# A change to a kernel

A Trainium2 kernel in raw Bass. Each change is traced through the code before it is run; then its result is given, and at the end why.

## The inputs

From the reference program:

~~~python
D_MODEL = 1024
BATCH = 1
SEQ = 256
DEPTH = 2
HEAD_DIM = 64
MLA_HEADS = 8
MLA_Q_RANK = 192
MLA_KV_RANK = 128
MLA_NOPE = 64
MLA_ROPE = 32
MLA_V = 64
ROPE_THETA = 10000.0
FOX_HEADS = 8
DSA_HEADS = 8
IDX_HEADS = 8
IDX_DIM = 32
DSA_MAX_TOPK = 256
N_BRANCH = 3
BRANCH_WIDTH = MLA_HEADS * MLA_V
D_FF = 2816
CONV_WIDTH = 3
Q_BLOCK = 128
LN_EPS = 1e-5
RMS_EPS = 1e-6
DEEPNORM_ALPHA = (2 * DEPTH) ** 0.25
DEEPNORM_BETA = (8 * DEPTH) ** -0.25
SPLIT_SIZES = (
    MLA_Q_RANK, MLA_KV_RANK, MLA_ROPE,
    FOX_HEADS * HEAD_DIM, FOX_HEADS * HEAD_DIM, FOX_HEADS * HEAD_DIM, FOX_HEADS,
    DSA_HEADS * HEAD_DIM, HEAD_DIM, HEAD_DIM,
    IDX_HEADS * IDX_DIM, IDX_DIM, IDX_HEADS,
    N_BRANCH * D_MODEL,
)
D_IN = sum(SPLIT_SIZES)
kernel_name = 'hybrid_mla_fox_dsa_deepnorm'
_drawn_inputs = setup_inputs
def setup_inputs(seed: int = 0) -> dict:
    key = jax.random.key(seed)
    ks = jax.random.split(key, 20)
    f32 = jnp.float32
    nrm = lambda k, shape, scale: jax.random.normal(k, shape, f32) * scale
    x = nrm(ks[0], (BATCH, SEQ, D_MODEL), 1.0)
    start = jax.random.randint(ks[1], (BATCH, 1), 0, 1024, dtype=jnp.int32)
    positions = start + jnp.arange(SEQ, dtype=jnp.int32)[None, :]
    w_in = nrm(ks[2], (DEPTH, D_MODEL, D_IN), D_MODEL ** -0.5)
    b_gate = nrm(ks[3], (DEPTH, N_BRANCH, D_MODEL), 0.02)
    b_forget = 1.0 + 3.0 * jax.random.uniform(ks[4], (DEPTH, FOX_HEADS), f32)
    mla_q_norm = 1.0 + nrm(ks[5], (DEPTH, MLA_Q_RANK), 0.02)
    mla_kv_norm = 1.0 + nrm(ks[6], (DEPTH, MLA_KV_RANK), 0.02)
    mla_w_uq = nrm(ks[7], (DEPTH, MLA_Q_RANK, MLA_HEADS * (MLA_NOPE + MLA_ROPE)), MLA_Q_RANK ** -0.5)
    mla_w_ukv = nrm(ks[8], (DEPTH, MLA_KV_RANK, MLA_HEADS * (MLA_NOPE + MLA_V)), MLA_KV_RANK ** -0.5)
    w_branch = nrm(ks[9], (DEPTH, N_BRANCH, BRANCH_WIDTH, D_MODEL), DEEPNORM_BETA * BRANCH_WIDTH ** -0.5)
    w_out = nrm(ks[10], (DEPTH, D_MODEL, D_MODEL), DEEPNORM_BETA * D_MODEL ** -0.5)
    ln1_g = 1.0 + nrm(ks[11], (DEPTH, D_MODEL), 0.02)
    ln1_b = nrm(ks[12], (DEPTH, D_MODEL), 0.02)
    ffn_w_up = nrm(ks[13], (DEPTH, D_MODEL, 2 * D_FF), D_MODEL ** -0.5)
    ffn_conv_w = nrm(ks[14], (DEPTH, CONV_WIDTH, D_FF), CONV_WIDTH ** -0.5)
    ffn_conv_b = nrm(ks[15], (DEPTH, D_FF), 0.02)
    ffn_w_down = nrm(ks[16], (DEPTH, D_FF, D_MODEL), DEEPNORM_BETA * D_FF ** -0.5)
    ln2_g = 1.0 + nrm(ks[17], (DEPTH, D_MODEL), 0.02)
    ln2_b = nrm(ks[18], (DEPTH, D_MODEL), 0.02)
    return {'x': x, 'positions': positions, 'w_in': w_in, 'b_gate': b_gate, 'b_forget': b_forget,
            'mla_q_norm': mla_q_norm, 'mla_kv_norm': mla_kv_norm, 'mla_w_uq': mla_w_uq, 'mla_w_ukv': mla_w_ukv,
            'w_branch': w_branch, 'w_out': w_out, 'ln1_g': ln1_g, 'ln1_b': ln1_b,
            'ffn_w_up': ffn_w_up, 'ffn_conv_w': ffn_conv_w, 'ffn_conv_b': ffn_conv_b, 'ffn_w_down': ffn_w_down,
            'ln2_g': ln2_g, 'ln2_b': ln2_b}
def setup_inputs(seed=0):
    import zlib
    import numpy as np
    out = dict(_drawn_inputs(seed))
    spreads = {}
    factors = {'b_gate': 8.0, 'mla_q_norm': 8.0, 'mla_kv_norm': 8.0, 'ffn_conv_b': 8.0}
    for name, (base, spread) in spreads.items():
        noise = np.random.default_rng([zlib.crc32(name.encode()), seed]).standard_normal(out[name].shape)
        drawn = base * np.exp(spread * noise) if base else spread * noise
        out[name] = __import__('jax').numpy.asarray(drawn.astype(out[name].dtype))
    for name, factor in factors.items():
        out[name] = (out[name] * factor).astype(out[name].dtype)
    return out
~~~

## The kernel

This version passes the check below. Parts that the changes do not touch are left out, as marked.

~~~python
from contextlib import ExitStack
import numpy as np
import concourse.bass as bass
from concourse import mybir
F32 = mybir.dt.float32
# ... lines 6 to 11 stand in the diff
P = 128
T = 256
NT = T // P
DM = 1024
KD = DM // P
H = 8
NB = 3
HD = 64
ROPE = 32
# ... lines 21 to 38 left out
ZW = Z_IW + IH
PANEL = 2048
A_AT, FV_AT, FQ_AT, UQ_AT, FK_AT, KEYS_AT, IQ_AT, UKV_AT, SQ_AT = 0, 2, 4, 6, 7, 9, 10, 11, 12
GATE_AT = 14
BR_AT = GATE_AT + NB * KD // 2
# ... lines 44 to 50 left out
NHI, NLO = 4, 6
EARLY = (A_AT, A_AT + 1)
FIRST_SHIFT = 32
SKEWED = 4
UP_BY_TOKEN = 3
MASKED = 1e30
LOWEST = -3.0e38
TAKEN = -3.3e38
SLOTS = NB * H
PAIRS = SLOTS // 2
FOX, MLA, DSA = 0, 1, 2
# ... lines 62 to 67 stand in the diff
B_FEAT = (6, 7)
B_NOPE, B_ROPE = (0, 1), 2
B_VALUES = (2, 3)
B_TURNED_Q, B_TURNED_K = 5, 4
B_CUM = 4
B_INDEX = (0, 1, 2, 3)
B_PROJ = (4, 5, 7)
B_R = ((2, 3), (0, 1))
# ... lines 76 to 81 left out
FEATURE_NO = {p: sum(n for q, n in FEATURES if q < p) for p, _ in FEATURES}
FEATURE_TILES = sum(n for _, n in FEATURES)
BY_DVE = {FK_AT, FK_AT + 1, KEYS_AT}
PER = dict(
    weights_hi=NP, weights_lo=NP, panel_used=NP, first_hi=3, first_lo=3, third_hi=1, third_lo=1,
    x_ready_0=4, x_ready_1=4, x_turned=4 * NT, x_hi_ready=4 * NT, x_lo_ready=4 * NT,
    vectors_turned=1, vectors_ready=1, gate_bias_ready=1,
    tokens_product=2, tokens_even_ready=2, tokens_odd_ready=2,
    feature_product=7, features_by_act=10, features_by_dve=5,
    latent_squares=1, latent_rms=1, latents_normed=1, latents_turned=1, latents_scaled=1, latents_hi=1, latents_lo=1,
    mla_q_product=1, mla_q_ready=NT, rotations_ready=1, queries_rotated=1, rotated=1, mla_kv_product=2,
    mla_kv_even_ready=2, mla_kv_odd_ready=2,
    forget_logits_ready=1, forget_logs_ready=1, log_forgets_ready=1, decay_product=1, decay_ready=1,
    decay_masked=1,
# ... lines 96 to 102 stand in the diff
    residual_product=4, variances_ready=2 * NT, deviations_ready=2 * NT, up_tokens_product=UP_BY_TOKEN, up_tokens_ready=NT * UP_BY_TOKEN, up_turned=UP_BY_TOKEN,
    conv_first_tap=FT, conv_ready=FT, gelu_ready=FT, hidden_ready=FT, hidden_hi_ready=FT, hidden_lo_ready=FT,
)
def build_program(nc, x, positions, w_in, b_gate, b_forget, q_norm, kv_norm, w_uq, w_ukv, w_branch, w_out,
                  ln1_g, ln1_b, w_up, conv_w, conv_b, w_down, ln2_g, ln2_b, out):
    ctx = ExitStack()
    with ctx:
        def sb(name, shape, dt=F32):
            return ctx.enter_context(nc.sbuf_tensor(name, shape, dt))
        def sem(name):
            return ctx.enter_context(nc.semaphore(name))
# ... lines 114 to 162 left out
        s_gate_ready = sem("gate_ready")
        s_query_rope_turned = sem("query_rope_turned")
        s_key_rope_turned = sem("key_rope_turned")
        s_query_rope_ready = sem("query_rope_ready")
        s_key_rope_ready = sem("key_rope_ready")
        s_key_ropes_ready = sem("key_ropes_ready")
        s_scores_ready = sem("scores_ready")
        s_maxima_ready = sem("maxima_ready")
# ... lines 171 to 176 stand in the diff
        s_outputs_hi_ready = sem("outputs_hi_ready")
        s_outputs_lo_ready = sem("outputs_lo_ready")
        s_proj_product = sem("proj_product")
        s_proj_gated = sem("proj_gated")
        s_merged_added = sem("merged_added")
        s_merged_hi_ready = sem("merged_hi_ready")
        s_merged_lo_ready = sem("merged_lo_ready")
        s_residual_product = sem("residual_product")
# ... lines 185 to 195 left out
        loaded = [ctx.enter_context(nc.semaphore(f"w_loaded{i}")) for i in range(NLO + len(EARLY))]
        s_in = ctx.enter_context(nc.semaphore("inputs_loaded"))
        s_first_in = ctx.enter_context(nc.semaphore("first_quarter_loaded"))
# ... lines 199 to 208 left out
        def at(name, l, count):
            return l * PER[name] + count
# ... lines 211 to 229 left out
        ps = ctx.enter_context(nc.psum_tensor("ps", [P, 8, 512], F32))
        with ExitStack() as over:
            raw = over.enter_context(nc.sbuf_tensor("raw", [P, NLO, PANEL], F32))
        w_lo = sb("w_lo", [P, NLO, PANEL], F32R)
        w_hi = sb("w_hi", [P, NHI, PANEL], F32R)
        x_tok = sb("x_tok", [P, NT, DM])
        sb("beside_x", [P, PADS[0]])
        xt_hi = sb("xt_hi", [P, KD, T], F32R)
# ... lines 238 to 253 left out
        with ExitStack() as over:
            over.enter_context(nc.sbuf_tensor("beside_early", [P, 48], F32))
            early_hi = over.enter_context(nc.sbuf_tensor("early_hi", [P, 2, 4 * ZW], F32R))
# ... lines 257 to 262 left out
        def sized(stack):
            return lambda name, shape, dt=F32: stack.enter_context(nc.sbuf_tensor(name, shape, dt))
        with ExitStack() as att:
            sa = sized(att)
            z1 = sa("z1", [P, NT, ZW])
            gates_early = sa("gates_early", [P, SLOTS // 2, T])
            with ExitStack() as over:
                so = sized(over)
                rel_first = so("rel_first", [P, 4, T])
                rel_second = so("rel_second", [P, 4, 2 * T])
            gates_late = sa("gates_late", [P, SLOTS // 2, T])
            with ExitStack() as over:
# ... lines 275 to 281 stand in the diff
            with ExitStack() as over:
                so = sized(over)
                mg_hi = so("mg_hi", [P, KD, T], F32R)
                mg_lo = so("mg_lo", [P, KD, T], F32R)
            qm_t = sa("qm_t", [P, H, T])
            km_t = sa("km_t", [P, H, T])
            v_tok = sa("v_tok", [P, NT, H * HD])
            sa("beside_last", [P, PADS[3]])
            with ExitStack() as over:
                so = sized(over)
                ot_hi_last = so("ot_hi_last", [P, 4, T], F32R)
                ot_lo_last = so("ot_lo_last", [P, 4, T], F32R)
# ... lines 294 to 297 left out
            with ExitStack() as over:
                so = sized(over)
                pts_odd = so("pts_odd", [P, 2, 3 * P])
# ... lines 301 to 310 left out
            with ExitStack() as lat:
                sl = sized(lat)
# ... lines 313 to 315 left out
                with ExitStack() as over:
                    so = sized(over)
                    c_f = so("c_f", [P, 3, T])
                    cn = so("cn", [P, NT, QR + KVR])
# ... lines 320 to 323 left out
            with ExitStack() as heads:
                sh = sized(heads)
                prob = sh("prob", [P, 2, 2, 3 * P])
# ... lines 327 to 331 left out
        with ExitStack() as ffn:
            sf = sized(ffn)
# ... lines 334 to 349 left out
            with ExitStack() as over:
                early_raw = over.enter_context(nc.sbuf_tensor("early_raw", [P, 2, 4 * ZW], F32))
            early_lo = sf("early_lo", [P, 2, 4 * ZW], F32R)
        with ExitStack() as start:
            ss = sized(start)
# ... lines 355 to 362 left out
        SPAN = (slice(0, P), slice(P, 3 * P))
# ... lines 364 to 373 left out
        def panel_raw(l, p):
            if is_early(l, p):
                return early_raw[:, p - A_AT, :]
            return raw[:, slot_of(l, p, NLO), FIRST_SHIFT if p in EARLY else 0:]
        def panel_lo(l, p):
            if is_early(l, p):
                return early_lo[:, p - A_AT, :]
            return w_lo[:, slot_of(l, p, NLO), FIRST_SHIFT if p in EARLY else 0:]
        def panel_hi(l, p):
            if is_early(l, p):
                return early_hi[:, p - A_AT, :]
            return w_hi[:, slot_of(l, p, NHI), FIRST_SHIFT if p in EARLY else 0:]
        def turned(i):
            return pts_odd if i % 2 else pts_even
# ... lines 388 to 392 left out
        def column(w, c0, f):
            return w[:, c0 + f:c0 + f + 1] if isinstance(f, int) else w[:, bass.ds(f + c0, 1)]
        def tile_at(w, f):
            return w[:, f, :] if isinstance(f, int) else w[:, bass.ds(f, 1), :].rearrange("p a t -> p (a t)")
        def gate_at(u):
            half = gates_early if u < SLOTS // 2 else gates_late
            return half[:, u % (SLOTS // 2), :]
        def split_behind(l, p):
# ... lines 401 to 411 stand in the diff
            k = KD // 2
            return ((slice(None), slice(k * half, k * half + k), slice(P * t, P * t + P)),
                    ps[:, B_X[t][half], :].rearrange("p (k t) -> p k t", t=P))
        def by_head(w, n):
            return w.rearrange("p (h n) -> p h n", n=n)
        def plain_psum(a):
            return ps[HD * a:HD * a + HD, B_NOPE[0]:B_NOPE[1] + 1, :].rearrange("p b (j t) -> p (b j) t", j=2)
        def plain(w, a):
# ... lines 420 to 431 left out
        def loaded_count(l, p):
            return 16 * sum(loads(*divmod(g, NP)) for g in range(l * NP + p + 1)
                            if slot_of(*divmod(g, NP), NLO) == slot_of(l, p, NLO))
# ... lines 435 to 439 left out
        def halves(l, p):
# ... lines 441 to 474 left out
            if p < BR_AT:
                return cut(w_in, 0, KD, C_GATE + T * (p - GATE_AT), 256)
# ... lines 477 to 489 left out
        def first_panel(half):
            panel, rows, to = view(panel_raw(0, A_AT), 4, ZW), 256 * half, 0
            pieces = []
            for c, n in TOK_COLS:
                pieces.append((panel[:, 2 * half:2 * half + 2, to:to + n], weight_rows(w_in, 0, rows, 256, c, n)))
                to += n
            return pieces
# ... lines 497 to 506 left out
                return [(P, slice(0, H * QK)), (QR - P, slice(H * QK, 2 * H * QK))]
            if p == UKV_AT:
                return [(P, slice(0, 1024))]
            if p >= DOWN_AT:
                return [(P, slice(0, 512 * DOWN_K[(p - DOWN_AT) % len(DOWN_K)]))]
            return [(P, slice(0, PANEL))]
        block = ctx.enter_context(nc.Block())
        @block.sync
        def _(sp):
# ... lines 516 to 525 stand in the diff
            load_x(1, 0)
            load_x(0, 1)
            load_x(1, 1)
            big, more, values_in = halves(0, 1)[:3]
            sp.dma_start(*big).then_inc(s_third_in, 16)
            sp.dma_start(*values_in).then_inc(s_third_in, 16)
            sp.dma_start(*more).then_inc(loaded[slot_of(0, 1, NLO)], 16)
            for l in range(DEPTH):
                for p in range(NP):
                    if used_before(l, p, NLO):
# ... lines 536 to 541 stand in the diff
                    if t == 0:
                        sp.wait_ge(s_x_ready_0, normed(DEPTH, 0, half))
                    else:
                        sp.wait_ge(s_x_ready_1, normed(DEPTH, 0, half))
                    sp.dma_start(out[0, P * t:P * t + P, cols], x_tok[:, t, cols]).then_inc(s_out, 16)
            sp.wait_ge(s_out, 16 * 2 * NT)
        @block.tensor
        def _(pe):
            def product(dst, a_hi, a_lo, b_hi, b_lo, first, last):
                pe.matmul(dst, a_hi, b_hi, start=first, stop=False)
# ... lines 552 to 556 left out
            def token_half(l, p, t, k_of, nk, ncol, lhs, dst, first, last):
                whi, wlo = view(panel_hi(l, p), nk, ncol), view(panel_lo(l, p), nk, ncol)
                tok = slice(P * t, P * t + P)
                for k in range(nk):
                    ins = product(dst, lhs[0][:, k_of + k, tok], lhs[1][:, k_of + k, tok], whi[:, k, :], wlo[:, k, :],
                                  first and k == 0, last and k == nk - 1)
                return ins
            def by_token(l, p, k_of, nk, ncol, lhs, banks, first, last):
                pe.wait_ge(s_weights_lo, at("weights_lo", l, p + 1))
                for t in range(NT):
                    yield t, token_half(l, p, t, k_of, nk, ncol, lhs, ps[:, banks[t], 0:ncol], first, last)
            def one_token_first(l, panels, lhs, turn):
                for t in range(NT):
                    for n, (p, c, k_of, nk, first, last) in enumerate(panels):
# ... lines 571 to 578 left out
                        else:
                            ins = token_half(l, p, t, k_of, nk, 512, lhs, ps[:, B_R[c][t], :], first,
# ... lines 581 to 598 left out
            def keep_clock_up(bank, n):
                for _ in range(n):
# ... lines 601 to 617 left out
            def first_token_panel():
                whi, wlo = view(panel_hi(0, A_AT), 4, ZW), view(panel_lo(0, A_AT), 4, ZW)
                for t in range(NT):
                    pe.wait_ge(s_x_lo_ready, t + 1)
                    for k in range(4):
# ... lines 623 to 633 left out
                        ins = product(ps[:, B_TOK[0][t], 0:ZW], xt_hi[:, k, tok], xt_lo[:, k, tok], whi[:, k, :], wlo[:, k, :],
                                      k == 0, False)
                ins.then_inc(s_panel_used, 1)
            def second_token_panel():
                whi, wlo = view(panel_hi(0, A_AT + 1), 4, ZW), view(panel_lo(0, A_AT + 1), 4, ZW)
                for k in range(4):
# ... lines 640 to 643 left out
                    for t in range(NT):
# ... lines 645 to 647 left out
                        ins = product(ps[:, B_TOK[0][t], 0:ZW], xt_hi[:, 4 + k, tok], xt_lo[:, 4 + k, tok], whi[:, k, :],
# ... lines 649 to 652 left out
            def token_panel(l, chunk, half):
                if chunk == 0:
                    pe.wait_ge(s_x_lo_ready, at("x_lo_ready", l, 4))
                first, ncol = ((A_AT, ZW), (FV_AT, H * HD))[chunk]
                for t, ins in by_token(l, first + half, 4 * half, 4, ncol, (xt_hi, xt_lo), B_TOK[chunk], half == 0, half == 1):
# ... lines 658 to 660 left out
            def token_panel_half(l, t, chunk, half):
                first, ncol = ((A_AT, ZW), (FV_AT, H * HD))[chunk]
                if t == 0:
                    pe.wait_ge(s_weights_lo, at("weights_lo", l, first + half + 1))
                pe.wait_ge(s_x_lo_ready, at("x_lo_ready", l, 2 * t + half + 1))
                ins = token_half(l, first + half, t, 4 * half, 4, ncol, (xt_hi, xt_lo), ps[:, B_TOK[chunk][t], 0:ncol],
# ... lines 667 to 678 left out
            def feature_panel(l, p):
# ... lines 680 to 683 left out
                for i in range(n):
# ... lines 685 to 687 left out
                    for k in range(KD):
                        ins = product(feature_psum(p, i), whi[:, k, cols], wlo[:, k, cols], xt_hi[:, k, :], xt_lo[:, k, :],
# ... lines 690 to 737 left out
            def gate_tile(l, s):
                p = GATE_AT + s // 2
# ... lines 740 to 747 left out
                for k in range(KD):
                    ins = product(ps[:, B_GATE[s % 2], 0:T], whi[:, k, cols], wlo[:, k, cols],
                                  xt_hi[:, k, :], xt_lo[:, k, :], k == 0, k == KD - 1)
# ... lines 751 to 788 left out
            def scores(l, i):
# ... lines 790 to 799 left out
                        if b == MLA:
                            q, k = qm_t[0:QK, 2 * j + a, :], km_t[0:QK, 2 * j + a, :]
                        elif b == FOX:
                            q, k = spread_rows(fq_t, a)[:, j, :], spread_rows(fk_t, a)[:, j, :]
                        else:
                            q, k = spread_rows(sq_t, a)[:, j, :], spread_rows(sk_t, a)
                        ins = pe.matmul(ps[:, B_S[a], SPAN[t]], q[:, P * t:P * t + P], k[:, 0:P * (t + 1)],
                                        start=True, stop=True)
# ... lines 808 to 823 stand in the diff
                    b, j = divmod(i, 4)
                    dst = ps[:, B_O, T * (i % 2):T * (i % 2) + T]
                    for c, cols in ((0, slice(0, T)), (1, slice(T, 3 * P))):
                        for a in range(2):
                            h = 2 * j + a
                            if b == DSA:
                                v = z1[:, c, Z_SV:Z_SV + HD]
                            else:
                                v = (fv, v_tok)[b][:, c, HD * h:HD * h + HD]
                            ins = pe.matmul(dst[HD * a:HD * a + HD, P * c:T], v, turned(i)[:, a, cols], start=c == 0, stop=c == 1)
                ins.then_inc(s_pairs_output, 1)
            def branch_panel(l, q, tiles=range(4)):
# ... lines 836 to 839 left out
                for jj in tiles:
                    u = 8 * n + 4 * c + jj
                    if u < 2:
                        pe.wait_ge(s_gate_ready, at("gate_ready", l, SLOTS - 1 + u))
# ... lines 844 to 853 left out
            def ffn_up(l, f):
# ... lines 855 to 858 left out
                for i in range(2):
                    for k in range(KD):
                        cols = slice(P * i, P * i + P)
                        ins = product(ps[:, B_UP[f % len(B_UP)], T * i:T * i + T], whi[:, k, cols], wlo[:, k, cols],
                                      xt_hi[:, k, :], xt_lo[:, k, :], k == 0, k == KD - 1)
                ins.then_inc(s_panel_used, 1)
            def up_by_token(l, t, f, turn):
# ... lines 866 to 871 left out
                for k in range(KD):
# ... lines 873 to 876 left out
                    ins = product(ps[:, B_UP_TOK[f], 0:2 * P], xt_hi[:, k, tok], xt_lo[:, k, tok], whi[:, k, :], wlo[:, k, :],
# ... lines 878 to 880 left out
                else:
                    ins.then_inc(s_panel_used, 1)
                if turn:
                    turn_x(l, 1, 1, (1,))
            def turn_up(l, f):
                pe.wait_ge(s_up_tokens_ready, at("up_tokens_ready", l, UP_BY_TOKEN + f + 1))
                for i in range(2):
                    for t in range(NT):
# ... lines 889 to 898 stand in the diff
                    keep_clock_up(B_X[1][1], 8)
                    turn_x(l, 0, 0, (0,))
                    keep_clock_up(B_X[1][1], 20)
                    first_token_panel()
                    second_token_panel()
                    token_panel(l, 1, 0)
                    token_panel(l, 1, 1)
                    turn_vectors(l)
# ... lines 907 to 931 left out
                feature_panel(l, SQ_AT)
                index_logits(l, 0)
                feature_panel(l, SQ_AT + 1)
                index_logits(l, 1)
                for s in range(LAST_SLOT + 1):
                    if s < SLOTS:
                        gate_tile(l, s)
                    if SLOTS <= s:
# ... lines 940 to 954 stand in the diff
                    branch_panel(l, q)
                one_token_first(l, [(OUT_AT + i, i % 2, 4 * (i // 2), 4, i < 2, i >= 2) for i in range(4)], (mg_hi, mg_lo), 2)
                for f in range(UP_BY_TOKEN):
                    up_by_token(l, 0, f, f == UP_BY_TOKEN - 1)
                for f in range(UP_BY_TOKEN):
                    up_by_token(l, 1, f, False)
                turn_up(l, 0)
                turn_up(l, 1)
# ... lines 963 to 967 left out
                for c in range(2):
                    for g in range(ng if c == 0 else ng - SKEWED):
                        k0, nk = sum(DOWN_K[:g]), DOWN_K[g]
                        if c == 0:
                            pe.wait_ge(s_hidden_lo_ready, at("hidden_lo_ready", l, k0 + nk))
                        for t, ins in by_token(l, DOWN_AT + ng * c + g, k0, nk, 512, (ht_hi, ht_lo), B_R[c],
                                               g == 0, g == ng - 1):
                            if g == ng - 1 and t == 0:
                                ins.then_inc(s_residual_product, 1)
# ... lines 977 to 983 stand in the diff
                if l == DEPTH:
                    return
                act.wait_ge(loaded[slot_of(l, p, NLO)], loaded_count(l, p))
                if used_before(l, p, NHI):
                    act.wait_ge(s_panel_used, used_before(l, p, NHI))
                for n, cols in panel_extents(p):
                    ins = act.activation(panel_hi(l, p)[0:n, cols], panel_raw(l, p)[0:n, cols], ACT.Copy)
                ins.then_inc(s_weights_hi, 1)
            def x_hi(l, j, t, parts=range(2)):
                for half in parts:
                    act.wait_ge(s_x_turned, at("x_turned", l, x_order(l, j, t, half) + 1))
                    dst, src = x_half(t, half)
                    act.activation(xt_hi[dst], src, ACT.Copy).then_inc(s_x_hi_ready, 1)
# ... lines 997 to 1000 left out
            def features_out(l, p):
                dst, scale, at0 = {FQ_AT: (fq_t, -HD ** -0.5, 0), FQ_AT + 1: (fq_t, -HD ** -0.5, 2), IQ_AT: (iq_t, 1.0, 0),
                                   SQ_AT: (sq_t, -HD ** -0.5, 0), SQ_AT + 1: (sq_t, -HD ** -0.5, 2)}[p]
                first = {FQ_AT: 1, FQ_AT + 1: 2, IQ_AT: 5, SQ_AT: 6, SQ_AT + 1: 7}[p]
                for i in range(2):
                    if i == 0:
                        act.wait_ge(s_feature_product, at("feature_product", l, first))
# ... lines 1008 to 1031 left out
            def gate(l, s):
                if s % 2 == 1:
                    act.wait_ge(s_panel_used, at("panel_used", l, GATE_AT + s // 2 + 1))
# ... lines 1035 to 1038 left out
            def query_rope_out(l):
                act.wait_ge(s_query_rope_turned, at("query_rope_turned", l, 1))
                for r in range(4):
                    src = ps[ROPE * r:ROPE * r + ROPE, B_TURNED_Q, :].rearrange("p (g t) -> p g t", g=2)
                    ins = act.activation(qm_t[HD:QK, r:H:4, :], src, ACT.Copy)
                ins.then_inc(s_query_rope_ready, 1)
            def key_rope_out(l):
                act.wait_ge(s_key_rope_turned, at("key_rope_turned", l, 1))
                act.activation(km_t[HD:QK, 0, :], ps[0:ROPE, B_TURNED_K, 0:T], ACT.Copy).then_inc(s_key_rope_ready, 1)
            def softmax_exp(l, i, a):
                act.wait_ge(s_maxima_ready, at("maxima_ready", l, 2 * i + a + 1))
                for t in range(NT):
                    p = prob[:, i % 2, a, SPAN[t]]
                    ins = act.activation(p, p, ACT.Exp, scale=-1.0, bias=least[:, i % 2, a, t:t + 1],
# ... lines 1053 to 1059 stand in the diff
                act.activation(two_outputs(g)[0], ps[:, B_O, :].rearrange("p (i t) -> p i t", i=2),
                               ACT.Copy).then_inc(s_outputs_hi_ready, 1)
            def merged_hi(l, j):
                act.wait_ge(s_merged_added, at("merged_added", l, (NB - 2) * KD + j + 1))
                act.activation(mg_hi[:, j, :], merged[:, j, :], ACT.Copy, scale=0.5).then_inc(s_merged_hi_ready, 1)
            def deviation(l, j, t):
                act.wait_ge(s_variances_ready, at("variances_ready", l, NT * j + t + 1))
                act.activation(dev[:, t:t + 1], mv[:, t, 1:2], ACT.Sqrt, bias=eps[:, 0:1]).then_inc(s_deviations_ready, 1)
            def up_tokens_out(l, t, f):
# ... lines 1069 to 1080 left out
            def gelu(l, f, buf, first):
                act.wait_ge(s_conv_ready, at("conv_ready", l, f + 1))
                if not first:
# ... lines 1084 to 1088 left out
            def load_vectors(l):
                one = bass.ds(l, 1)
                for dst, src in (
# ... lines 1092 to 1098 left out
                ):
                    act.dma_start(dst, src).then_inc(s_vecs, 16)
# ... lines 1101 to 1104 left out
            for dst, src in first_panel(0)[2:]:
                act.dma_start(dst, src).then_inc(s_first_in, 16)
            act.wait_ge(s_setup, 1)
            act.activation(scratch[:, 0:1], eps[:, 0:1], ACT.Copy)
            for dst, src in first_panel(1)[2:]:
                act.dma_start(dst, src).then_inc(loaded[slot_of(0, 0, NLO)], 16)
            for dst, src in halves(0, 1)[3:]:
                act.dma_start(dst, src).then_inc(s_third_in, 16)
            for l in range(DEPTH):
                if l == 0:
                    for part, cols in enumerate(FIRST_PARTS):
                        if part == 1:
                            x_hi(l, 0, 0, (0,))
                        if part == 0:
                            act.wait_ge(s_first_in, 16 * len(TOK_COLS))
                        elif part == 1:
                            act.wait_ge(s_second_in, 16)
                        else:
                            act.wait_ge(loaded[slot_of(0, 0, NLO)], loaded_count(0, 0))
# ... lines 1124 to 1130 left out
                    for half, cols in enumerate(PANEL_HALVES):
                        if half == 0:
                            act.wait_ge(s_third_in, 16 * len(TOK_COLS))
                        else:
                            act.wait_ge(loaded[slot_of(0, 1, NLO)], loaded_count(0, 1))
# ... lines 1136 to 1146 left out
                for p in range(GATE_AT):
# ... lines 1148 to 1194 left out
                    if p == FV_AT + 1:
                        act.wait_ge(s_forget_logits_ready, at("forget_logits_ready", l, 1))
                        act.activation(fe[:], fe[:], ACT.Exp)
                        act.drain()
                        act.activation(fl[:], fe[:], ACT.Ln, bias=1.0).then_inc(s_forget_logs_ready, 1)
                features_out(l, SQ_AT + 1)
                index_relu(l, 1)
                split_hi(l, GATE_AT + 2)
# ... lines 1203 to 1213 stand in the diff
                    if s % 2 == 1 and s < SLOTS:
                        split_hi(l, GATE_AT + s // 2 + 3)
                    if s < SLOTS - 1:
                        gate(l, s)
                    if SLOTS <= s:
                        split_hi(l, BR_AT + s - SLOTS + 3)
                outputs_hi(l, PAIRS // 2 - 1)
                split_hi(l, OUT_AT)
# ... lines 1222 to 1280 left out
        def _(dve):
# ... lines 1282 to 1290 left out
            def x_lo(l, j, t, half):
                dve.wait_ge(s_x_hi_ready, at("x_hi_ready", l, x_order(l, j, t, half) + 1))
                dst, src = x_half(t, half)
                dve.tensor_tensor(xt_lo[dst], src, xt_hi[dst].bitcast(F32), ALU.subtract).then_inc(s_x_lo_ready, 1)
# ... lines 1295 to 1342 left out
            def rotate(first, second, c, s, tmp, out1, out2):
                for i, (a, b) in enumerate(((first, c), (second, s), (first, s), (second, c))):
# ... lines 1345 to 1373 left out
                dve.drain()
                dve.match_replace(ixw[:, SPAN[t]], top8[:], ixw[:, SPAN[t]], TAKEN)
            def selection(l):
                dve.drain()
                dve.tensor_scalar(selm[:], ixw[:], (LOWEST + TAKEN) / 2, MASKED, ALU.is_gt, ALU.mult)
                dve.drain()
                dve.tensor_tensor(selm[:], selm[:], mask3[:], ALU.add)
            def row_least(l, i):
# ... lines 1382 to 1388 stand in the diff
                    h = 2 * j + a
                    for t in range(NT):
                        src, dst = ps[:, B_S[a], SPAN[t]], prob[:, i % 2, a, SPAN[t]]
                        if b == DSA:
                            dve.scalar_tensor_tensor(dst, dist[:, t, 0:P * (t + 1)], 2.0 ** -(8 * (h + 1) / H), src,
                                                     ALU.mult, ALU.add)
                    if b == DSA:
                        dve.drain()
                    for t in range(NT):
                        src, dst = ps[:, B_S[a], SPAN[t]], prob[:, i % 2, a, SPAN[t]]
                        if b == DSA:
                            src = dst
# ... lines 1401 to 1404 left out
                        ins = dve.tensor_tensor_reduce(dst, src, more, 1.0, 3.0e38, ALU.add, ALU.min,
                                                       accum_out=least[:, i % 2, a, t:t + 1])
                    ins.then_inc(s_maxima_ready, 1)
            def normalise(l, i):
                dve.wait_ge(s_probs_ready, at("probs_ready", l, 2 * i + 2))
                dve.reciprocal(rinv[:, i % 2, :, :], rsum[:, i % 2, :, :])
                dve.drain()
                for a in range(2):
                    for t in range(NT):
                        p = prob[:, i % 2, a, SPAN[t]]
# ... lines 1415 to 1421 stand in the diff
                hi, lo = two_outputs(g)
                dve.tensor_tensor(lo, ps[:, B_O, :].rearrange("p (i t) -> p i t", i=2), hi.bitcast(F32),
                                  ALU.subtract).then_inc(s_outputs_lo_ready, 1)
            def merge(l, q, tiles=range(4)):
                n, c = divmod(q, 2)
                if q == 0 and 0 in tiles:
                    dve.wait_ge(s_gate_ready, at("gate_ready", l, SLOTS))
                for jj in tiles:
# ... lines 1430 to 1508 left out
            def hidden(l, f, buf, first):
                dve.wait_ge(s_gelu_ready, at("gelu_ready", l, f + 1))
                if not first:
# ... lines 1512 to 1525 left out
            for l in range(DEPTH):
# ... lines 1527 to 1555 left out
                for p in range(GATE_AT):
# ... lines 1557 to 1581 left out
                        dve.tensor_copy(plain(km_t, 1), plain_psum(1)).then_inc(s_mla_kv_odd_ready, 1)
                    if p == FV_AT + 1:
                        forget_logits(l)
                    if p == 4:
                        log_forget(l)
                    if p == FK_AT + 1:
                        rotate_keys(l)
                    if l == 0 and p == SQ_AT:
                        dve.wait_ge(s_setup, 2)
# ... lines 1591 to 1597 stand in the diff
                    if s % 2 == 0 and s < SLOTS:
                        split_lo(l, GATE_AT + s // 2 + 2)
# ... lines 1600 to 1606 stand in the diff
                        split_lo(l, BR_AT + 2)
                        merge(l, 0, (2,))
                        normalise(l, PAIRS - 1)
                        merge(l, 0, (3,))
                    if s == SLOTS + 1:
                        merge(l, 1, (0, 1))
                        probs_even_out(l, PAIRS - 1)
                        merge(l, 1, (2, 3))
                    if s == SLOTS + 2:
                        merge(l, 2)
                    if SLOTS <= s:
                        split_lo(l, BR_AT + s - SLOTS + 3)
# ... lines 1619 to 1624 left out
                outputs_lo(l, PAIRS // 2 - 1)
# ... lines 1626 to 1687 left out
        def _(pool):
            def positions_turned():
# ... lines 1690 to 1703 left out
                    pool.drain()
                    pool.tensor_tensor(ang[:], shift[:], ang[:], ALU.add)
                    pool.drain()
                pool.tensor_scalar(angc[:], ang[:], np.pi / 2, 1.0, ALU.add, ALU.mult)
                pool.drain()
                pool.tensor_scalar(turns[:], angc[:], np.pi, -2 * np.pi, ALU.is_gt, ALU.mult)
                pool.drain()
                pool.tensor_tensor(angc[:], angc[:], turns[:], ALU.add)
# ... lines 1712 to 1717 stand in the diff
            pool.wait_ge(s_pool, 1)
            pool.affine_select(out=ident[:], in_=ident[:], compare_op=ALU.not_equal, fill=1.0, base=0,
                               pattern=[[-1, P]], channel_multiplier=1).then_inc(s_pool, 1)
            pool.wait_ge(s_pool, 2)
            pool.tensor_copy(ident_b[:], ident[:]).then_inc(s_const, 1)
            for c in (0, 2):
                block_ = mask3[:, P * c:P * c + P]
                ins = pool.affine_select(out=block_, in_=block_, compare_op=ALU.is_ge, fill=MASKED, base=0,
# ... lines 1726 to 1732 left out
            for l in range(DEPTH):
# ... lines 1734 to 1740 left out
                for t in range(NT):
# ... lines 1742 to 1746 left out
                        if h == 0:
                            pool.tensor_scalar(ix[:, SPAN[t]], r, w, 1.0, ALU.mult, ALU.mult)
                        else:
                            pool.tensor_scalar(r, r, w, 1.0, ALU.mult, ALU.mult)
                    for h in range(1, IH):
                        r = rel[:, h % 4, keys * (h // 4):keys * (h // 4) + keys]
                        pool.drain()
                        pool.tensor_tensor(ix[:, SPAN[t]], ix[:, SPAN[t]], r, ALU.add)
# ... lines 1755 to 1760 stand in the diff
                        pool.wait_ge(s_merged_added, at("merged_added", l, u - 2 * KD + 1))
                    pool.tensor_tensor(merged[:, u % KD, :], merged[:, u % KD, :], gated[:, u % NGATED, :],
                                       ALU.add).then_inc(s_merged_added, 1)
    return nc
_ARGS = ["x", "positions", "w_in", "b_gate", "b_forget", "mla_q_norm", "mla_kv_norm", "mla_w_uq", "mla_w_ukv",
         "w_branch", "w_out", "ln1_g", "ln1_b", "ffn_w_up", "ffn_conv_w", "ffn_conv_b", "ffn_w_down", "ln2_g", "ln2_b"]
def kernel(**inputs):
    import concourse.bacc as bacc
# ... lines 1769 to 1775 left out
~~~

## The check

Each version is built for the chip and then run in the instruction-level simulator with its race detector on. The run must end, and the outputs must be finite and agree with the reference within bounds. A version can fail by a data race, a semaphore race, a deadlock, NaN or inf, wrong values, a read of memory that it has not written, or a refusal by the build. The simulator fills memory that was never written with NaN and refuses most reads of bytes that still belong to an earlier tile.

## Change 1, to the kernel above

~~~diff
--- before.py
+++ after.py
@@ -6,6 +6,7 @@
 F32R = mybir.dt.float32r
 BF16 = mybir.dt.bfloat16
 I32 = mybir.dt.int32
+U16 = mybir.dt.uint16
 ACT = mybir.ActivationFunctionType
 ALU = mybir.AluOpType
 AX = mybir.AxisListType
@@ -62,6 +63,8 @@
 W_BRANCH = (1, 0, 2)
 LAG_S, LAG_E, LAG_T, LAG_V = 1, 2, 3, 4
 LAST_SLOT = 2 * (PAIRS - 1) + LAG_V
+CROSSED = range(2, PAIRS - 2)
+LAG_X = 5
 B_S, B_PT, B_GATE, B_O, B_QK = (0, 1), (2, 3), (4, 5), 6, 7
 B_TOK = ((0, 1), (2, 3))
 B_LAT = (4, 5)
@@ -96,7 +99,8 @@
     index_product=NT, index_relu_ready=NT, index_masked=NT, selection_ready=1,
     gate_product=SLOTS // 2, gate_ready=SLOTS, query_rope_turned=1, key_rope_turned=1, query_rope_ready=1, key_rope_ready=1, key_ropes_ready=1,
     scores_ready=PAIRS, maxima_ready=SLOTS, probs_ready=SLOTS, probs_normed=SLOTS,
-    probs_turned=SLOTS, turned_even_ready=PAIRS, turned_odd_ready=PAIRS,
+    probs_turned=2 * (PAIRS - len(CROSSED)), turned_even_ready=PAIRS - len(CROSSED), turned_odd_ready=PAIRS - len(CROSSED),
+    probs_split=2 * len(CROSSED), probs_crossed=len(CROSSED), probs_joined=2 * len(CROSSED),
     pairs_output=PAIRS // 2, outputs_hi_ready=PAIRS // 2, outputs_lo_ready=PAIRS // 2,
     proj_product=NB * KD * 3 // 4, proj_gated=NB * KD, merged_added=(NB - 1) * KD, merged_hi_ready=KD,
     merged_lo_ready=KD,
@@ -171,6 +175,9 @@
         s_probs_ready = sem("probs_ready")
         s_probs_normed = sem("probs_normed")
         s_probs_turned = sem("probs_turned")
+        s_probs_split = sem("probs_split")
+        s_probs_crossed = [sem(f"probs_crossed_{a}") for a in range(2)]
+        s_probs_joined = sem("probs_joined")
         s_turned_even_ready = sem("turned_even_ready")
         s_turned_odd_ready = sem("turned_odd_ready")
         s_pairs_output = sem("pairs_output")
@@ -275,7 +282,13 @@
                 so = sized(over)
                 merged = so("merged", [P, KD, T])
                 gated = so("gated", [P, NGATED, T])
+            with ExitStack() as over:
+                so = sized(over)
+                prob_halves = so("prob_halves", [P, 2, 2, 3 * P], U16)
             fq_t = sa("fq_t", [P, 4, T])
+            with ExitStack() as over:
+                so = sized(over)
+                halves_crossed = so("halves_crossed", [P, 2, 6, P], U16)
             fk_t = sa("fk_t", [P, 4, T])
             fv = sa("fv", [P, NT, H * HD])
             sa("beside_merged", [P, PADS[2]])
@@ -401,11 +414,17 @@
             if l == 0:
                 return [p + 2] if p >= 1 else []
             return {0: [], 1: [4], 2: [5], 3: []}.get(p, [p + 2])
+        def crossed_before(i, a):
+            return 2 * (i - CROSSED.start) + a
+        def turned_no(i):
+            return i if i < CROSSED.start else i - len(CROSSED)
+        def values_slot(g):
+            return 4 * g + LAG_V + (3 if 2 * g in CROSSED else 2)
         def even_slot_pair(s, lag):
             i, odd = divmod(s - lag, 2)
             return [i] if not odd and 0 <= i < PAIRS else []
-        def fourth_slot_pairs(s, lag):
-            return [i // 2 for i in even_slot_pair(s, lag) if i % 2]
+        def values_in(s):
+            return [g for g in range(PAIRS // 2) if values_slot(g) == s]
         def spread_rows(w, a):
             return w[HD * a:HD * a + HD]
         def x_half(t, half):
@@ -516,10 +535,17 @@
             def load_x(t, half):
                 cols = slice(512 * half, 512 * half + 512)
                 sp.dma_start(x_tok[:, t, cols], x[0, P * t:P * t + P, cols]).then_inc(s_x_in[2 * half + t], 16)
+            def cross_probs(l, i):
+                for a in range(2):
+                    n = crossed_before(i, a)
+                    sp.wait_ge(s_probs_split, at("probs_split", l, n + 1))
+                    if l > 0 or n >= 2:
+                        sp.wait_ge(s_probs_joined, at("probs_joined", l, n - 1))
+                    sp.dma_start_transpose(halves_crossed[:, a], prob_halves[:, a].rearrange("p u k -> p (u k)")).then_inc(s_probs_crossed[a], 16)
             load_x(0, 0)
-            (dst, src), values_in = first_panel(0)[:2]
+            (dst, src), first_values_in = first_panel(0)[:2]
             sp.dma_start(dst[:, 0:1, :], src[:, 0:1, :]).then_inc(s_first_in, 16)
-            sp.dma_start(*values_in).then_inc(s_first_in, 16)
+            sp.dma_start(*first_values_in).then_inc(s_first_in, 16)
             sp.dma_start(dst[:, 1:2, :], src[:, 1:2, :]).then_inc(s_second_in, 16)
             for dst, src in first_panel(1)[:2]:
                 sp.dma_start(dst, src).then_inc(loaded[slot_of(0, 0, NLO)], 16)
@@ -536,6 +562,8 @@
                         sp.wait_ge(s_panel_used, used_before(l, p, NLO))
                     for dst, src in halves(l, p) if (l, p) not in ((0, 0), (0, 1)) else []:
                         sp.dma_start(dst, src).then_inc(loaded[slot_of(l, p, NLO)], 16)
+                    if p - GATE_AT - NLO in CROSSED:
+                        cross_probs(l, p - GATE_AT - NLO)
             for t in range(NT):
                 for half in range(2):
                     cols = slice(512 * half, 512 * half + 512)
@@ -808,16 +836,19 @@
                 ins.then_inc(s_scores_ready, 1)
             def turn_probs(l, i):
                 if i > 0:
-                    pe.wait_ge(s_turned_even_ready, at("turned_even_ready", l, i))
-                    pe.wait_ge(s_turned_odd_ready, at("turned_odd_ready", l, i))
+                    pe.wait_ge(s_turned_even_ready, at("turned_even_ready", l, turned_no(i)))
+                    pe.wait_ge(s_turned_odd_ready, at("turned_odd_ready", l, turned_no(i)))
                 for a in range(2):
                     pe.wait_ge(s_probs_normed, at("probs_normed", l, 2 * i + a + 1))
                     for c in range(3):
                         ins = pe.transpose(ps[:, B_PT[a], P * c:P * c + P], prob[:, i % 2, a, P * c:P * c + P], ident[:])
                     ins.then_inc(s_probs_turned, 1)
             def values(l, g):
-                pe.wait_ge(s_turned_even_ready, at("turned_even_ready", l, 2 * g + 2))
-                pe.wait_ge(s_turned_odd_ready, at("turned_odd_ready", l, 2 * g + 2))
+                if 2 * g in CROSSED:
+                    pe.wait_ge(s_probs_joined, at("probs_joined", l, crossed_before(2 * g + 2, 0)))
+                else:
+                    pe.wait_ge(s_turned_even_ready, at("turned_even_ready", l, turned_no(2 * g + 1) + 1))
+                    pe.wait_ge(s_turned_odd_ready, at("turned_odd_ready", l, turned_no(2 * g + 1) + 1))
                 if g > 0:
                     pe.wait_ge(s_outputs_lo_ready, at("outputs_lo_ready", l, g))
                 for i in (2 * g, 2 * g + 1):
@@ -889,10 +920,6 @@
                         ins = pe.transpose(ps[:, B_UP[f % len(B_UP)], T * i + P * t:T * i + P * t + P],
                                            u_tok[:, t, f, P * i:P * i + P], ident[:])
                 ins.then_inc(s_up_turned, 1)
-            def products_behind_last():
-                for first in range(0, 64, 8):
-                    for _ in range(6):
-                        pe.matmul(ps[:, 4, 0:T], xt_hi[:, 0, first:first + P], w_hi[:, 0, 0:T], start=True, stop=True)
             pe.wait_ge(s_const, N_CONST)
             for l in range(DEPTH):
                 if l == 0:
@@ -940,15 +967,16 @@
                         branch_panel(l, s - SLOTS, (0, 1))
                     for i in even_slot_pair(s, LAG_S):
                         scores(l, i)
-                    for i in even_slot_pair(s, LAG_T):
-                        turn_probs(l, i)
-                    for g in fourth_slot_pairs(s, LAG_V):
+                    for g in values_in(s):
                         if s < SLOTS:
                             pe.transpose(ps[:, B_QK, 0:P], ident[:], ident[:])
                         else:
                             pe.wait_ge(s_maxima_ready, at("maxima_ready", l, SLOTS))
                             pe.transpose(ps[:, B_S[0], 0:P], ident[:], ident[:])
                         values(l, g)
+                    for i in even_slot_pair(s, LAG_T):
+                        if i not in CROSSED:
+                            turn_probs(l, i)
                     if SLOTS <= s:
                         branch_panel(l, s - SLOTS, (2, 3))
                 for q in range(LAST_SLOT - SLOTS + 1, 2 * NB):
@@ -977,7 +1005,6 @@
                         ins.then_inc(s_panel_used, 1)
                 one_token_first(l, [(NP - ng + g, 1, sum(DOWN_K[:g]), DOWN_K[g], False, g == ng - 1)
                                     for g in range(ng - SKEWED, ng)], (ht_hi, ht_lo), SKEWED - 1 if l < DEPTH - 1 else None)
-            products_behind_last()
         @block.scalar
         def _(act):
             def split_hi(l, p):
@@ -1053,7 +1080,7 @@
                                          accum_out=rsum[:, i % 2, a, t:t + 1])
                 ins.then_inc(s_probs_ready, 1)
             def probs_odd_out(l, i):
-                act.wait_ge(s_probs_turned, at("probs_turned", l, 2 * i + 2))
+                act.wait_ge(s_probs_turned, at("probs_turned", l, 2 * turned_no(i) + 2))
                 act.activation(turned(i)[:, 1, :], ps[:, B_PT[1], 0:3 * P], ACT.Copy).then_inc(s_turned_odd_ready, 1)
             def outputs_hi(l, g):
                 act.wait_ge(s_pairs_output, at("pairs_output", l, g + 1))
@@ -1203,11 +1230,12 @@
                 act.wait_ge(s_gate_bias_ready, at("gate_bias_ready", l, 1))
                 for s in range(LAST_SLOT + 1):
                     for i in even_slot_pair(s, LAG_T + 1):
-                        probs_odd_out(l, i)
+                        if i not in CROSSED:
+                            probs_odd_out(l, i)
                     for i in even_slot_pair(s, LAG_E):
                         softmax_exp(l, i, 0)
                         softmax_exp(l, i, 1)
-                    for g in fourth_slot_pairs(s, LAG_V + 1):
+                    for g in values_in(s - 1):
                         outputs_hi(l, g)
                     if s == SLOTS - 1:
                         gate(l, s)
@@ -1382,7 +1410,10 @@
                 b, j = divmod(i, 4)
                 dve.wait_ge(s_scores_ready, at("scores_ready", l, i + 1))
                 if i >= 2:
-                    dve.wait_ge(s_probs_turned, at("probs_turned", l, 2 * i - 2))
+                    if i - 2 in CROSSED:
+                        dve.wait_ge(s_probs_split, at("probs_split", l, crossed_before(i - 2, 2)))
+                    else:
+                        dve.wait_ge(s_probs_turned, at("probs_turned", l, 2 * turned_no(i - 2) + 2))
                 if i == 0:
                     dve.wait_ge(s_decay_masked, at("decay_masked", l, 1))
                 for a in range(2):
@@ -1415,7 +1446,7 @@
                         ins = dve.tensor_scalar(p, p, rinv[:, i % 2, a, t:t + 1], None, ALU.mult)
                     ins.then_inc(s_probs_normed, 1)
             def probs_even_out(l, i):
-                dve.wait_ge(s_probs_turned, at("probs_turned", l, 2 * i + 1))
+                dve.wait_ge(s_probs_turned, at("probs_turned", l, 2 * turned_no(i) + 1))
                 dve.tensor_copy(turned(i)[:, 0, :], ps[:, B_PT[0], 0:3 * P]).then_inc(s_turned_even_ready, 1)
             def outputs_lo(l, g):
                 dve.wait_ge(s_outputs_hi_ready, at("outputs_hi_ready", l, g + 1))
@@ -1591,7 +1622,7 @@
                         dve.scalar_tensor_tensor(dist[:], dist[:], -1.0, dist[:], ALU.mult, ALU.max)
                 for s in range(LAST_SLOT + 1):
                     for i in even_slot_pair(s, LAG_T + 1):
-                        if i < PAIRS - 1:
+                        if i < PAIRS - 1 and i not in CROSSED:
                             probs_even_out(l, i)
                     for i in even_slot_pair(s, LAG_E):
                         row_least(l, i)
@@ -1600,7 +1631,7 @@
                     for i in even_slot_pair(s, LAG_E + 1):
                         if i < PAIRS - 1:
                             normalise(l, i)
-                    for g in fourth_slot_pairs(s, LAG_V + 1):
+                    for g in values_in(s - 1):
                         outputs_lo(l, g)
                     if s == SLOTS:
                         merge(l, 0, (0, 1))
@@ -1712,6 +1743,18 @@
                 pool.drain()
                 pool.tensor_scalar(ang[:], ang[:], PI_BELOW, -PI_BELOW, ALU.min, ALU.max)
                 pool.tensor_scalar(angc[:], angc[:], PI_BELOW, -PI_BELOW, ALU.min, ALU.max).then_inc(s_setup, 1)
+            def split_probs(l, i):
+                if i == CROSSED.start:
+                    pool.wait_ge(s_scores_ready, at("scores_ready", l, 4))
+                for a in range(2):
+                    pool.wait_ge(s_probs_normed, at("probs_normed", l, 2 * i + a + 1))
+                    pool.tensor_copy(prob_halves[:, a], prob[:, i % 2, a, :].bitcast(U16).rearrange("p (k u) -> p u k", u=2)).then_inc(s_probs_split, 1)
+            def join_probs(l, i):
+                pool.wait_ge(s_pairs_output, at("pairs_output", l, i // 2))
+                for a in range(2):
+                    pool.wait_ge(s_probs_crossed[a], 16 * at("probs_crossed", l, i - CROSSED.start + 1))
+                    pool.tensor_copy(turned(i)[:, a, :].bitcast(U16).rearrange("p (k u) -> p u k", u=2),
+                                     halves_crossed[:, a].rearrange("p (u c) t -> p u (c t)", u=2)).then_inc(s_probs_joined, 1)
             pool.memset(ident[:], 0.0)
             pool.memset(mask3[:], 0.0)
             pool.memset(tri[:], 1.0).then_inc(s_pool, 1)
@@ -1755,6 +1798,9 @@
                     pool.drain()
                     pool.affine_select(out=ixw[:, SPAN[t]], in_=ix[:, SPAN[t]], compare_op=ALU.is_ge, fill=LOWEST,
                                        base=P * t, pattern=[[-1, P * (t + 1)]], channel_multiplier=1).then_inc(s_index_masked, 1)
+                for i in CROSSED:
+                    split_probs(l, i)
+                    join_probs(l, i)
                 for u in range(KD, NB * KD):
                     pool.wait_ge(s_proj_gated, at("proj_gated", l, u + 1))
                     if u >= 2 * KD:
~~~

### Trace

1. Hunks in order.
 - `U16` is added.
 - `CROSSED = range(2, PAIRS - 2)` and `LAG_X = 5` are added; no printed line reads `LAG_X`.
 - `PER`: `probs_turned` 8, `turned_*_ready` 4, `probs_split` 16, `probs_crossed` 8, `probs_joined` 16.
 - Four semaphores are added.
 - `prob_halves` is allocated at the start of `fq_t`, `halves_crossed` at the start of `fk_t`.
 - Helpers: `crossed_before`, `turned_no`, `values_slot`, `values_in`.
 - SP: `cross_probs`, a renamed local, and a call in the panel loop.
 - PE: waits in `turn_probs` and `values`, values issued before turns, `products_behind_last` removed.
 - ACT and DVE: renumbered waits, crossed pairs skipped, `row_least` waits on splits.
 - Pool: `split_probs` and `join_probs`.

2. Constants. `SLOTS` = 24, `PAIRS` = 12, `CROSSED` = 2..9, `LAST_SLOT` = 26. Turned pairs are 0, 1, 10, 11, and `turned_no` gives 0, 1, 2, 3. That is 4 copies per parity and 8 turns per layer, equal to `PER`. Splits and joins are 8 × 2 = 16, and each `s_probs_crossed[a]` gets 8 DMAs. All match.

3. Layout of the transpose. The source is `[P, 768]` with column u*384 + k. The destination `[P, 6, P]` has block 3u + c, so `halves_crossed[p, a, 3u+c, t]` holds half u of `prob[t, 128c+p]`. The join reads `"p (u c) t -> p u (c t)"` and writes half u of element 128c + t. The removed PE path left the same `turned[p, 128c+t] = prob[t, 128c+p]`. A u16 copy that passes through fp32 is exact, since values stay below 2^24.

4. Legality. The Trainium skill's DMA page puts the plain transpose on SP or ACT, with 2-byte data, an SBUF destination and partitions a multiple of 16. SP issues it, the dtype is U16 and there are 128 partitions. 32-byte alignment is needed: the second half starts 1536 bytes on, a multiple of 32; the base is not checked here. Pool touches only SBUF (`prob`, `prob_halves`, `halves_crossed`, `turned`). Only SP transposes in the printed lines, so there is one transposing stream.

5. Space. `prob_halves` is 2·2·384·2 = 3072 bytes inside `fq_t`'s 4096; `halves_crossed` is 2·6·128·2 = 3072 inside `fk_t`'s 4096. No growth results.

6. Could Pool overwrite FOX operands still being read? FOX pairs are 0..3. `split_probs` at i = 2 waits `s_scores_ready` for 4, so the scores of pair 3 are complete. The first crossing waits `s_probs_split` 1, which follows from it. Both `fq_t` and `fk_t` are dead by then.

7. `merged` also starts where `fq_t` starts and takes 8192 bytes, covering both new buffers. DVE merges from slot 24. Are the joins finished? `values_slot(4)` = 16 + 4 + 3 = 23, and `values(l, 4)` waits `probs_joined` for `crossed_before(10, 0)` = 16. PE issues `branch_panel(l, 0, ...)` in slot 24, after that wait. The merge consumes its product; the exact wait line in `merge` is left out, but a merge cannot read a product without it. Join 9 therefore precedes the first `merged` write.

8. `prob_halves` reuse. Pool runs split(i), join(i), split(i+1). `join_probs(i)` waits 16·(i−1) on each `s_probs_crossed[a]`, so both DMAs have read their source before it is refilled.

9. `halves_crossed` reuse. For i = 3, a = 0, n = 2: the wait is joined 1, which is join (2, 0). For i = 9, a = 1, n = 15: the wait is 14, join (8, 1). Layer 1, n = 0: 16 − 1 = 15, join (9, 0) of layer 0; n = 1: 16. Each is the reader of exactly that half. The same waits mean only one DMA per `s_probs_crossed[a]` is in flight, so its partial increments cannot fill another's count.

10. `prob` reuse. `row_least(4)` overwrites pair 2's half after `crossed_before(2, 2)` = 2 splits. `row_least(11)` waits `crossed_before(9, 2)` = 16. For i = 2 and 3 the waits are turns 2 and 4, as before.

11. `turned` reuse. `join(2)` and `join(3)` wait `pairs_output` 1, the reader of pairs 0 and 1; `join(4)` waits 2, the reader of pairs 2 and 3; `join(9)` waits 4, the reader of pairs 6 and 7. Pair 10 returns to PE: its turn is in slot 23, now after `values(4)`. Matmuls finish in program order, so `probs_turned` 5 and 6 come after PE has read `turned(8)`; the ACT and DVE copies wait for those. Pair 11's turn in slot 25 covers `turned(9)` likewise. The move of `values` closes what would otherwise be a race.

12. PSUM. `turn_probs(10)` waits both copies at 2, the reads of pair 1 from banks 2 and 3. `turn_probs(11)` waits 3. `values(5)` in slot 26 waits 4. `B_O` remains guarded by `outputs_lo_ready` g. The warming transpose uses bank 7 below slot 24; its slots move to 11, 15, 19, 23. `B_PROJ` writes bank 7 from slot 24 on the same engine.

13. Can the chain block? Values slots are 6, 11, 15, 19, 23, 26. In slot 11 PE needs join 3: normalise(3) is DVE slot 9, exp is slot 8, scores are slot 7. SP reaches `cross_probs(3)` at p = 23, after panel 17's release around slot 7. `join(4)` needs `values(1)`, which of the joins needs only 2 and 3: no cycle. `row_least(6)` (slot 14) needs split 4, needing join 3 and normalise(4) at slot 11.

14. Last trip: `cross_probs(9)` at p = 29 follows panel 23's release, slot 19; normalise(9) is slot 21; `values(4)` is slot 23. SP then loads panel 30, first wanted by ACT's `split_hi` in slot 25. ACT in slot 13 wants panel 23, behind `cross_probs(2)`, which depends on slot 7 work. Pool's index work precedes its first split and takes ACT's relus from before the slot loop; a few of its waits are left out.

15. Outputs. ACT and DVE use `values_in(s - 1)`: groups at slots 7, 12, 16, 20, 24, with group 5 after the loop. Each output is emitted once, in order.

16. Names. SP's unpack `big, more, values_in = ...` makes that name local to SP; SP never calls the helper, and its earlier use became `first_values_in`. The removed final products had no reader or increment.

17. Weighing. No fault follows from the printed lines. The riskiest access is the transposing DMA into `fk_t`'s bytes, later covered by `merged`: `s_scores_ready` 4 opens it and the `probs_joined` wait in `values(4)` closes it. The remainder is how the builder treats `dma_start_transpose` with a three-dimensional destination, its base alignment, and size-changing bitcasts. The forecast is a pass.

Verdict before the run: it passes the check (chance of passing: 77 in 100).

### Result

The version passed the check. It also gave the right result on a Trainium2 chip.

## Why change 1 passed

A near version failed with a semaphore race:

~~~text
SemaphoreRace: Pool (I-10290) waits for semaphore $161 probs_crossed >= 16, which can be met by SP (I-127) (incremented it to 16) and also by SP (I-129) (incremented it to 32): on hardware the wait may pass after either.
~~~

From that version to this one:

~~~diff
--- before.py
+++ after.py
@@ -101,5 +101,5 @@
     scores_ready=PAIRS, maxima_ready=SLOTS, probs_ready=SLOTS, probs_normed=SLOTS,
     probs_turned=2 * (PAIRS - len(CROSSED)), turned_even_ready=PAIRS - len(CROSSED), turned_odd_ready=PAIRS - len(CROSSED),
-    probs_split=2 * len(CROSSED), probs_crossed=2 * len(CROSSED), probs_joined=2 * len(CROSSED),
+    probs_split=2 * len(CROSSED), probs_crossed=len(CROSSED), probs_joined=2 * len(CROSSED),
     pairs_output=PAIRS // 2, outputs_hi_ready=PAIRS // 2, outputs_lo_ready=PAIRS // 2,
     proj_product=NB * KD * 3 // 4, proj_gated=NB * KD, merged_added=(NB - 1) * KD, merged_hi_ready=KD,
@@ -177,5 +177,5 @@
         s_probs_turned = sem("probs_turned")
         s_probs_split = sem("probs_split")
-        s_probs_crossed = sem("probs_crossed")
+        s_probs_crossed = [sem(f"probs_crossed_{a}") for a in range(2)]
         s_probs_joined = sem("probs_joined")
         s_turned_even_ready = sem("turned_even_ready")
@@ -542,5 +542,5 @@
                     if l > 0 or n >= 2:
                         sp.wait_ge(s_probs_joined, at("probs_joined", l, n - 1))
-                    sp.dma_start_transpose(halves_crossed[:, a], prob_halves[:, a].rearrange("p u k -> p (u k)")).then_inc(s_probs_crossed, 16)
+                    sp.dma_start_transpose(halves_crossed[:, a], prob_halves[:, a].rearrange("p u k -> p (u k)")).then_inc(s_probs_crossed[a], 16)
             load_x(0, 0)
             (dst, src), first_values_in = first_panel(0)[:2]
@@ -1753,5 +1753,5 @@
                 pool.wait_ge(s_pairs_output, at("pairs_output", l, i // 2))
                 for a in range(2):
-                    pool.wait_ge(s_probs_crossed, 16 * at("probs_crossed", l, crossed_before(i, a) + 1))
+                    pool.wait_ge(s_probs_crossed[a], 16 * at("probs_crossed", l, i - CROSSED.start + 1))
                     pool.tensor_copy(turned(i)[:, a, :].bitcast(U16).rearrange("p (k u) -> p u k", u=2),
                                      halves_crossed[:, a].rearrange("p (u c) t -> p u (c t)", u=2)).then_inc(s_probs_joined, 1)
~~~

Each pair sends two transposing DMAs from SP. In the first crossed pair, `n` is 0 and 1 and `if l > 0 or n >= 2` is false, so nothing between them waits for a join: both may be in flight. The near version put both on one `s_probs_crossed`. Its Pool wait for 16 could be met by SP (I-127) or SP (I-129), as the message says.

The deciding rule is in the message and on the Trainium skill's DMA page: completion is not FIFO per issuing engine, and two DMAs in flight must not share a semaphore when a wait counts only one of them, since increments from one can fill the other's count.

Here `.then_inc(s_probs_crossed[a], 16)` gives each half its own semaphore. The next DMA of the same half waits on `at("probs_joined", l, n - 1)`. For `n` = 2 that is 1, the join of the first pair's half 0, which itself waited for that half's DMA at 16. For `n` = 15 it is 14; for `n` = 0 in layer 1 it is 15, and for `n` = 1 it is 16. So one DMA per semaphore is in flight.

`PER` follows: `probs_crossed=len(CROSSED)` is 8, and Pool waits for 16 times 1 to 8 in layer 0 and 9 to 16 in layer 1. The same join wait protects `halves_crossed[:, a]` from being overwritten before it is read.

The trace in hindsight. The forecast was right. Step 9 decided it: it recounts the joins awaited as 1, 14, 15 and 16, and states that one DMA per `s_probs_crossed[a]` is in flight, so partial increments cannot fill another's count. The near run shows that hazard. The pass settles the doubts left in steps 4 and 17 on base alignment, the transposing DMA's three-dimensional destination and the `U16` bitcasts: built, simulated and right on the chip. Step 4 did not check the base, step 7 rested on the left-out wait in `merge`, and step 14 on a few left-out Pool waits.

To carry over. When a change issues several DMAs whose completions a consumer awaits one by one, check that no two in flight share a semaphore, and find the wait that holds back the next DMA on each semaphore until the previous DMA's increments have all arrived or the wait for them has passed.
